# A change to a kernel

A Trainium2 kernel in Tile. Each change is traced through the code before it is run; then its result is given, and at the end why.

## The inputs

From the reference program:

~~~python
D_MODEL = 1024
BATCH = 1
SEQ = 512
DEPTH = 1
CHUNK = 64
EPS = 1e-6
A_HEADS = 8
A_DK = 128
A_DV = 128
A_QK = A_HEADS * A_DK
A_V = A_HEADS * A_DV
CONV_W = 4
CONV_CH = 2 * A_QK + A_V
B_HEADS = 8
B_DK = 128
B_DV = 128
B_K = B_HEADS * B_DK
B_V = B_HEADS * B_DV
IN_SPLITS = (A_QK, A_QK, A_V, A_HEADS, A_HEADS, A_V, B_K, B_V, B_K, B_V, D_MODEL, D_MODEL)
IN_WIDTH = 3 * A_QK + 2 * A_V + 2 * A_HEADS + 2 * B_K + 2 * B_V + 2 * D_MODEL
N_KEYS = 128
N_EXPERTS = N_KEYS * N_KEYS
P_HEADS = 8
P_DKEY = 256
P_DHALF = P_DKEY // 2
P_TOPK = 16
P_TOKEN_BLOCK = 128
kernel_name = 'hybrid_gdn_hgrn2_peer_block'
_drawn_inputs = setup_inputs
def setup_inputs(seed: int = 0) -> dict:
    key = jax.random.key(seed)
    ks = jax.random.split(key, 20)
    def nrm(k, shape, scale):
        return jax.random.normal(k, shape, jnp.float32) * scale
    x = nrm(ks[0], (BATCH, SEQ, D_MODEL), 1.0)
    norm1 = 1.0 + nrm(ks[1], (DEPTH, D_MODEL), 0.02)
    w_in = nrm(ks[2], (DEPTH, D_MODEL, IN_WIDTH), D_MODEL ** -0.5)
    conv_a = nrm(ks[3], (DEPTH, CONV_W, CONV_CH), CONV_W ** -0.5)
    a_log = jnp.log(jax.random.uniform(ks[4], (DEPTH, A_HEADS), jnp.float32, 1.0, 16.0))
    dt = jnp.exp(jax.random.uniform(ks[5], (DEPTH, A_HEADS), jnp.float32, math.log(1e-3), math.log(1e-1)))
    dt_bias = dt + jnp.log(-jnp.expm1(-dt))
    a_onorm = 1.0 + nrm(ks[6], (DEPTH, A_DV), 0.02)
    b_lower_bound = 1.0 + nrm(ks[7], (DEPTH + 1, B_K), 0.1)
    b_onorm = 1.0 + nrm(ks[8], (DEPTH, B_DV), 0.02)
    w_branch_a = nrm(ks[9], (DEPTH, A_V, D_MODEL), A_V ** -0.5)
    w_branch_b = nrm(ks[10], (DEPTH, B_V, D_MODEL), B_V ** -0.5)
    w_out = nrm(ks[11], (DEPTH, D_MODEL, D_MODEL), D_MODEL ** -0.5)
    norm2 = 1.0 + nrm(ks[12], (DEPTH, D_MODEL), 0.02)
    w_pq = nrm(ks[13], (DEPTH, D_MODEL, P_HEADS * P_DKEY), D_MODEL ** -0.5)
    sub_keys = nrm(ks[14], (DEPTH, 2, P_HEADS, N_KEYS, P_DHALF), P_DHALF ** -0.5)
    expert_u = nrm(ks[15], (DEPTH, N_EXPERTS, D_MODEL), D_MODEL ** -0.5)
    expert_v = nrm(ks[16], (DEPTH, N_EXPERTS, D_MODEL), P_HEADS ** -0.5)
    final_norm = 1.0 + nrm(ks[17], (D_MODEL,), 0.02)
    return {'x': x, 'norm1': norm1, 'w_in': w_in, 'conv_a': conv_a, 'a_log': a_log,
            'dt_bias': dt_bias, 'a_onorm': a_onorm, 'b_lower_bound': b_lower_bound,
            'b_onorm': b_onorm, 'w_branch_a': w_branch_a, 'w_branch_b': w_branch_b,
            'w_out': w_out, 'norm2': norm2, 'w_pq': w_pq, 'sub_keys': sub_keys,
            'expert_u': expert_u, 'expert_v': expert_v, 'final_norm': final_norm}
def setup_inputs(seed=0):
    import zlib
    import numpy as np
    out = dict(_drawn_inputs(seed))
    spreads = {}
    factors = {'a_onorm': 40.328,
     'b_lower_bound': 5.023,
     'b_onorm': 42.051,
     'final_norm': 23.588,
     'norm2': 14.812}
    for name, (base, spread) in spreads.items():
        noise = np.random.default_rng([zlib.crc32(name.encode()), seed]).standard_normal(out[name].shape)
        drawn = base * np.exp(spread * noise) if base else spread * noise
        out[name] = jnp.asarray(drawn.astype(out[name].dtype))
    for name, factor in factors.items():
        out[name] = (out[name] * factor).astype(out[name].dtype)
    return out
~~~

## The kernel

This version passes the check below. Parts that the changes do not touch are left out, as marked.

~~~python
import math
import numpy as np
from contextlib import ExitStack
import concourse.bass as bass
import concourse.tile as tile
from concourse import mybir
from concourse._compat import with_exitstack
F32 = mybir.dt.float32
F32R = mybir.dt.float32r
I32 = mybir.dt.int32
U32 = mybir.dt.uint32
U8 = mybir.dt.uint8
BF16 = mybir.dt.bfloat16
F16 = mybir.dt.float16
AF = mybir.ActivationFunctionType
OP = mybir.AluOpType
AX = mybir.AxisListType
PSUM = bass.MemoryType.PSUM
P = 128
T = 512
D = 1024
DC = D // P
H = 8
NC_ = T // P
NL = 7
EPS = 1e-6
NEG = -1e30
OFF = dict(a_q=0, a_k=1024, a_v=2048, a_beta=3072, a_alpha=3080, a_gate=3088, b_f=4112, b_i=5136,
           b_q=6160, b_gate=7184, g_a=8208, g_b=9232)
UW = 128
HEAD = ("a_k", "a_q", "b_q", "a_v", "b_f", "b_i", "b_gate", "a_gate")
ND = 384
NT = ND // P
NX = 16
NM = ND - NX
KP = 16
TB = 8
TS = 32
NPRE = 30
GSCALE = 32768.0
ABUF = 3
SUBN = 5
RB = dict(a_k=2, a_q=2, a_v=2, a_gate=2, b_f=2, b_q=2, b_i=2, b_gate=2)
WB = 3
PLB = 2
MMB = 2
G_UNITS = [(k, j) for k in ("g_a", "g_b") for j in range(8)]
GSPREAD = (4, 0, 1, 1, 0, 1, 0, 0)
NPROJ = 64 + 14
CT = 64
TAIL = 2
EARLY = 2
GPOS = 2
BIAS = (-600, -100, -50, 0, 0)
C4 = 4
NTWO = 4
SC1 = 9
W1 = 7
LB = 8
SC2 = 12
ACCV = (1, 2, 3, 4, 5, 6, 7)
HC = 8
HLIST = 17
DECODE = {1: (0, 1), 3: (2, 3), 5: (4, 5), 6: (6,)}
HEND = 3
HSTEP = 4
NDMA = 4
LISTS = (10, 26)
HSTART = 18
GPS = 4
ROWB = 5
LEAD = 3
LAG = 2
GB = 4
R1 = 2.66
R2 = 1.05
NCAND = 50
START = (16, 24, 29, 33, 36, 38, 40)
def unit_list():
    us = [(k, h) for h in range(8) for k in HEAD]
    us += [(k, j) for k in ("g_a", "g_b", "w_a", "w_b") for j in range(8)]
    us += [("w_out", j) for j in range(8)]
    us += [("w_pq", j) for j in range(16)]
    return us
UNITS = {u: i for i, u in enumerate(unit_list())}
def cmaj(v):
    return np.ascontiguousarray(v.reshape(-1, P).T)
def layout(inp):
    mats = {k: (inp["w_in"][0], o) for k, o in OFF.items()}
    mats["w_a"] = (inp["w_branch_a"][0], 0)
    mats["w_b"] = (inp["w_branch_b"][0], 0)
    mats["w_out"] = (inp["w_out"][0], 0)
    mats["w_pq"] = (inp["w_pq"][0], 0)
    wu = np.empty((len(UNITS), P, DC, UW), np.float32)
    for (k, j), i in UNITS.items():
        m, o = mats[k]
        wu[i] = m[:, o + j * UW:o + (j + 1) * UW].reshape(DC, P, UW).transpose(1, 0, 2)
    a = {}
    a["xT"] = np.ascontiguousarray(inp["x"][0].T.reshape(DC, P, T).transpose(1, 0, 2))
    a["wu"] = wu
    wab = inp["w_in"][0][:, OFF["a_beta"]:OFF["a_gate"]]
    a["wab"] = np.ascontiguousarray(wab.reshape(DC, P, 16).transpose(1, 0, 2))
    a["convw"] = np.ascontiguousarray(inp["conv_a"][0].reshape(4, 24, P).transpose(2, 1, 0))
    a["vecs"] = np.ascontiguousarray(np.concatenate(
        [cmaj(inp["norm1"][0]), cmaj(inp["norm2"][0]), cmaj(inp["final_norm"]),
         cmaj(inp["b_lower_bound"][0]), cmaj(inp["b_lower_bound"][1]),
         cmaj(inp["a_onorm"][0]), cmaj(inp["b_onorm"][0])], axis=1))
    a["subk"] = np.ascontiguousarray(inp["sub_keys"][0].transpose(3, 1, 0, 2).reshape(P, 16, P))
    a["norm2"] = np.ascontiguousarray(inp["norm2"][0])
    a["fnorm"] = np.ascontiguousarray(inp["final_norm"])
    u = inp["expert_u"][0]
    for k in ("u", "v"):
        e = inp["expert_" + k][0].reshape(P, P, D)
        a["e" + k] = np.ascontiguousarray(e.transpose(1, 0, 2)).reshape(P * P, D)
    a["eut"] = np.ascontiguousarray(u.reshape(P, P, DC, P).transpose(1, 3, 2, 0))
    a["rows"] = np.ascontiguousarray(np.concatenate([inp["a_log"], inp["dt_bias"]], axis=0))
    return a
class Flow:
    def __init__(self, nc):
        self.nc, self.pos = nc, 0
        self.eng, self.ready, self.used, self.slots, self.last = {}, {}, {}, {}, {}
        self.dma, self.ln = 0.0, False
        self.rounded, self.held = False, []
    def keys(self, ap):
        if hasattr(ap, "bass_ap"):
            ap = ap.bass_ap
        elif not hasattr(ap, "tensor"):
            return []
        if ap.tensor.space != bass.MemoryType.SB or not hasattr(ap.tensor, "tag"):
            return [(ap.tensor.name, 0)]
        dims = [list(d) for d in ap.ap]
        lo = ap.offset % dims[0][0] if dims[0][0] else ap.offset
        hi = lo + sum(max(d[0], 0) * (d[1] - 1) for d in dims[1:])
        return [(ap.tensor.name, q) for q in range(lo // 128, hi // 128 + 1)]
# ... lines 135 to 226 left out
    def wait(self, src, dst):
        if src == dst:
            return {"DVE": 127, "Pool": 96}.get(src, 0)
        return 900 if src == "dma" else 270 if dst == "PE" else 70 if src == "Pool" else 140 if src == "Activation" else 197
    def when(self, tiles):
        at = 0.0
# ... lines 233 to 244 left out
    def pe(self):
        return self.eng.get("PE", 0.0)
@with_exitstack
def build(ctx, tc, I, O):
    nc = tc.nc
    cst = ctx.enter_context(tc.tile_pool(name="cst", bufs=1))
    def mm(o, l, r, start=True, stop=True):
        nc.tensor.matmul(o, l, r, start=start, stop=stop)
    def act(o, i, f, **kw):
        nc.scalar.activation(o, i, f, **kw)
    vec, gps, pe = nc.vector, nc.gpsimd, nc.tensor
    def in_order(start):
        last = {}
        for ins in nc.cur_bb.bb.instructions[start:]:
            prev = last.get(ins.engine)
            if prev is not None:
                tc.add_manual_dep(ins, prev.name, mybir.DependencyInfo(
                    mybir.DependencyClass.NoSync, mybir.DependencyReason.DATA), reason="order")
            last[ins.engine] = ins
    mark = len(nc.cur_bb.bb.instructions)
    nc.scalar.preload_act_table_set("exp_and_others")
    vecs = cst.tile([P, 42], F32, name="vecs")
    nc.scalar.dma_start(vecs, I["vecs"])
    n1, n2, nf = vecs[:, 0:8], vecs[:, 8:16], vecs[:, 16:24]
    bl0, bl1 = vecs[:, 24:32], vecs[:, 32:40]
    aon, bon = vecs[:, 40:41], vecs[:, 41:42]
    convw = cst.tile([P, 24, 4], F32, name="convw")
    nc.scalar.dma_start(convw, I["convw"])
    rows = cst.tile([P, 2, 8], F32, name="rows")
    nc.scalar.dma_start(rows, I["rows"].partition_broadcast(P))
    ident = cst.tile([P, P], F32, name="ident")
    identb = cst.tile([P, P], BF16, name="identb")
    ut = cst.tile([P, P], F32, name="ut")
    neg = cst.tile([P, P], BF16, name="neg")
    ones2 = cst.tile([P, 2], F32, name="ones2")
    vec.memset(ones2, 1.0)
    onesm = cst.tile([P, P], F32, name="onesm")
    vec.memset(onesm, 1.0)
    mhalf = cst.tile([P, 32], F32, name="mhalf")
    vec.memset(mhalf, -0.5)
    sel32 = cst.tile([P, 32], BF16, name="sel32")
    sel4 = cst.tile([P, 4], BF16, name="sel4")
    id16 = cst.tile([32, 16, 16], F32, name="id16")
    minv = cst.tile([P, 16], F32, name="minv")
    idl = cst.tile([P, 32], F32, name="idl")
    mh = cst.tile([P, 5, NC_ * 16], U8, name="mh")
    lb2 = cst.tile([P, 8], F32, name="lb2")
    oml2 = cst.tile([P, 8], F32, name="oml2")
    noml2 = cst.tile([P, 8], F32, name="noml2")
    ci = cst.tile([P, P], I32, name="ci")
    ri = cst.tile([P, P], I32, name="ri")
    si = cst.tile([P, 32], I32, name="si")
    gps.iota(ci, pattern=[[1, P]], base=0, channel_multiplier=0)
    gps.iota(ri, pattern=[[0, P]], base=0, channel_multiplier=1)
# ... lines 299 to 306 left out
    i16 = cst.tile([32, 16, 16], F32, name="i16")
    gps.iota(i16, pattern=[[1, 16], [-1, 16]], base=0, channel_multiplier=0, allow_small_or_imprecise_dtypes=True)
    vec.tensor_scalar(id16, i16, 0.0, None, OP.is_equal)
    def late_constants(ini):
        mx = ini.tile([P, 8], F32, name="mx")
        e0 = ini.tile([P, 8], F32, name="e0")
        e1 = ini.tile([P, 8], F32, name="e1")
        vec.tensor_tensor(mx, bl0, bl1, OP.max)
        vec.tensor_tensor(e0, bl0, mx, OP.subtract)
        vec.tensor_tensor(e1, bl1, mx, OP.subtract)
        yield
        act(e0, e0, AF.Exp)
# ... lines 319 to 334 left out
        vec.tensor_scalar(rl, ri[:, 0:32], 31, None, OP.bitwise_and)
        vec.tensor_tensor(ge, rl, ci[:, 0:32], OP.is_gt)
        vec.tensor_tensor(le, rl, ci[:, 0:32], OP.is_lt)
        vec.tensor_tensor(idl, rl, ci[:, 0:32], OP.is_equal)
        vec.tensor_tensor(xi, rl, ci[:, 0:32], OP.bitwise_xor)
        for l in range(5):
            vec.tensor_scalar(sh, xi, l, None, OP.logical_shift_right)
            vec.tensor_scalar(lv, sh, 1, None, OP.is_equal)
            s = 1 << l
            if l == 4:
                vec.scalar_tensor_tensor(hv, lv, -1.0, ge, OP.mult, OP.mult)
                vec.tensor_copy(minv, hv[:, 0:16])
            vec.tensor_tensor(lv, lv, le, OP.mult)
            half = lv.rearrange("p (n u s) -> p n u s", u=2, s=s)[:, :, 1, :]
            for c in range(NC_):
                vec.tensor_copy(mh[:, l, c * 16:(c + 1) * 16].rearrange("p (n s) -> p n s", s=s), half)
    def rsq(out, ss, scale):
        n = out.shape[1]
        gps.tensor_scalar(out, ss, scale, EPS, OP.mult, OP.add)
        gps.tensor_tensor(out, out, mhalf[:, 0:n], OP.pow)
    def parts3(dst, src, scr):
        vec.tensor_copy(dst[:, 0, :], src)
        vec.tensor_tensor(scr, src, dst[:, 0, :], OP.subtract)
        vec.tensor_copy(dst[:, 1, :], scr)
        vec.tensor_tensor(dst[:, 2, :], scr, dst[:, 1, :], OP.subtract)
    dram = ctx.enter_context(tc.tile_pool(name="dram", bufs=1, space=bass.MemoryType.DRAM))
    x2D = dram.tile([T // P, P, D], F32, name="x2D")
    sgD = dram.tile([2, DC, P, T], F32, name="sgD")
    obD = dram.tile([H, P, T], F32, name="obD")
    gD = dram.tile([T // TS, P, P, TS], F32, name="gD")
    hxD = dram.tile([NX, D], F32, name="hxD")
    st1 = ctx.enter_context(ExitStack())
    x2pool = st1.enter_context(tc.tile_pool(name="x2pool", bufs=1))
    ogA = x2pool.tile([P, H, T], F32, name="ogA")
    x2T = ogA
    acc = x2pool.tile([P, T], F32, name="acc")
    wpool = st1.enter_context(tc.tile_pool(name="wpool", bufs=3))
    hpool = st1.enter_context(tc.tile_pool(name="hpool", bufs=1))
    hhi = hpool.tile([P, DC, T], F32R, name="hhi")
    hlo = hpool.tile([P, DC, T], F32R, name="hlo")
    st2 = st1.enter_context(ExitStack())
    def unscaled(src, g, c):
        act(hhi[:, c, :], src[:, c, :], AF.Copy, scale=g[:, c:c + 1])
        vec.scalar_tensor_tensor(hlo[:, c, :], src[:, c, :], g[:, c:c + 1], hhi[:, c, :].bitcast(F32), OP.mult, OP.subtract)
    def sumsq(src, c, pool, tag, bufs, eng=vec):
        sq = acc if c == 0 else pool.tile([P, T], F32, tag=tag, name="sq", bufs=bufs)
        act(sq, src[:, c, :], AF.Square)
        if c:
            eng.tensor_tensor(acc, acc, sq, OP.add)
    r4 = cst.tile([P, NC_], F32, name="r4")
    def token_scales(sums):
        for tt in range(NC_):
            mm(sums[:, 2 * tt:2 * tt + 2], acc[:, tt * P:(tt + 1) * P], ones2)
        vec.tensor_scalar(r4, sums[:, 0:8:2], 1.0 / D, EPS, OP.mult, OP.add)
        gps.tensor_tensor(r4, r4, mhalf[:, 0:NC_], OP.pow)
    def spread_scales(r, pool):
        rd = pool.tile([P, NC_, P], F32, tag="tmpP", name="rd", bufs=3)
        for tt in range(NC_):
            vec.tensor_scalar(rd[:, tt, :], ident, r4[:, tt:tt + 1], None, OP.mult)
            mm(r[:, tt * P:(tt + 1) * P], onesm, rd[:, tt, :])
    def scaled(src, g, c, r, t):
        vec.scalar_tensor_tensor(t, src[:, c, :], g[:, c:c + 1], r, OP.mult, OP.mult)
        return t
    def resplit(c, t):
        act(hhi[:, c, :], t, AF.Copy)
        (gps if c % 2 else vec).tensor_tensor(hlo[:, c, :], t, hhi[:, c, :].bitcast(F32), OP.subtract)
    hm = (hhi, hlo)
    ps = st2.enter_context(tc.tile_pool(name="ps", bufs=1, space=PSUM))
    order = []
    for h in range(H):
        us = [(k, h) for k in HEAD]
        for i in range(sum(GSPREAD[:h]), sum(GSPREAD[:h + 1])):
            us.insert(GPOS, G_UNITS[i])
        order += us
    order += G_UNITS[sum(GSPREAD):]
    order += [(k, j) for k in ("w_a", "w_b", "w_out") for j in range(DC)]
    N0 = len(order)
    for u in range(16):
        order.append(("w_pq", u))
        if u and u % 2 == 0 or u == 15:
            order.append(("u", (u - 1) // 2))
    order += [("u", b) for b in range(HC, NPRE)]
    raws, wts = {}, {}
    def w_load(src):
        raw = wpool.tile([P, DC, UW], F32, tag="wraw", name="wraw")
        nc.sync.dma_start(raw, src)
        return raw
    def w_split(raw, eng=gps):
        hi = wpool.tile([P, DC, UW], F32R, tag="whi", name="whi")
        lo = wpool.tile([P, DC, UW], F32R, tag="wlo", name="wlo")
        act(hi, raw, AF.Copy)
        if eng is None:
            act(lo, hi.bitcast(F32), AF.Copy, scale=-1.0)
            gps.dma_start(out=lo, in_=raw, accum_op=OP.add)
        else:
            eng.tensor_tensor(lo, raw, hi.bitcast(F32), OP.subtract)
        return hi, lo
    def w_raw(n):
        if n < len(order):
            kind, j = order[n]
            raws[n] = w_load(I["eut"][j] if kind == "u" else I["wu"][UNITS[kind, j]])
    def w_cut(n):
        if n < len(order):
            wts[n] = w_split(raws.pop(n), vec if n < 2 else gps if n < N0 + NDMA else None)
    def piece(p, w, c, m):
        whi, wlo = w
        mm(p, whi[:, c, :], m[0][:, c, :], c == 0, False)
        mm(p, wlo[:, c, :], m[0][:, c, :], False, False)
        mm(p, whi[:, c, :], m[1][:, c, :], False, c == DC - 1)
    def pst(tag, bufs, shape=(P, T)):
        return ps.tile(list(shape), F32, tag=tag, name=tag, bufs=bufs)
    flow = Flow(nc)
    with ExitStack() as ph:
        sb = ph.enter_context(tc.tile_pool(name="sb", bufs=1))
        def sbt(tag, bufs=1, shape=(P, T), dt=F32):
            return sb.tile(list(shape), dt, tag=tag, name=tag, bufs=bufs)
        xT = ogA
        raws[0] = wpool.tile([P, DC, UW], F32, tag="wraw", name="wraw")
        for c in range(DC):
            if c in (0, 2):
                cs = slice(2 * c, 2 * c + 4)
                nc.sync.dma_start(raws[0][:, cs, :], I["wu"][UNITS[order[0]]][:, cs, :])
            nc.sync.dma_start(xT[:, c, :], I["xT"][:, c, :])
        for n in range(1, 3):
            w_raw(n)
        wabr = sbt("wabr", 1, (P, DC, 16))
        nc.scalar.dma_start(wabr, I["wab"])
        pbuf = [sbt(f"P{s}", 1, (P, NC_, s)) for s in (32, 64)]
        beta, nbeta, nG, kds, gl, beG = [sbt(n, 1, (P, NC_, H)) for n in ("beta", "nbeta", "nG", "kds", "gl", "beG")]
        GT = sbt("GT", 1, (96, P), BF16)
        aT = sbt("aT")
        nbB = sbt("nbB", 1, (32, 16, H))
        bD = dram.tile([NC_, P, H], F32, name="bD")
        LD = [dram.tile([NC_, 16512], F32, name=f"LD{i}") for i in range(2)]
        XD = [dram.tile([NC_, 16512], F32, name=f"XD{i}") for i in range(2)]
        XTD = [dram.tile([NC_, 16512], F32, name=f"XTD{i}") for i in range(2)]
        def dfull(t):
            return t[:, 0:P * P].rearrange("c (i j) -> i c j", j=P)
        def ddiag(t):
            return t.rearrange("c k -> (c k)").rearrange("(b x) -> b x", x=2064)[:, 0:2048].rearrange(
                "b (i j) -> b i j", j=P)[:, :, 0:16]
        csl = [slice(c * P, (c + 1) * P) for c in range(NC_)]
        keep = sbt("keep")
        res = {}
        free = {k: 0 for k in HEAD}
        def drop(kind):
            free[kind] += 1
        def c3(t):
            return t.rearrange("p (c k) -> p c k", k=P)
        def bcc(t):
            return t[:, :, None].to_broadcast([P, NC_, P])
        def transpose4(src, pt, n=NC_):
            for c in range(n):
                pe.transpose(pt[:, csl[c]], src[:, csl[c]], ident)
            return pt
        def stat(pt, key):
            ss = sbt(key, 2, (P, NC_))
            for c in range(NC_):
                j = sbt("junk", 2, (P, P))
                act(j, pt[:, csl[c]], AF.Square, accum_out=ss[:, c:c + 1])
            return ss
        def setup():
            yield []
            wabh = sbt("wabh", 1, (P, DC, 16), F32R)
            wabl = sbt("wabl", 1, (P, DC, 16), F32R)
            act(wabh, wabr, AF.Copy)
            vec.tensor_tensor(wabl, wabr, wabh.bitcast(F32), OP.subtract)
            pab = pst("mC", 1)
            yield [wabl, hlo, pab]
            for c in range(DC):
                mm(pab[0:16, :], wabh[:, c, :], hhi[:, c, :], c == 0, False)
                mm(pab[0:16, :], wabl[:, c, :], hhi[:, c, :], False, False)
                mm(pab[0:16, :], wabh[:, c, :], hlo[:, c, :], False, c == DC - 1)
            abT = sbt("tmpA", 2)[0:16]
            vec.tensor_copy(abT, pab[0:16, :])
# ... lines 510 to 528 left out
            def fl(t):
                return t.rearrange("p c h -> p (c h)")
# ... lines 531 to 543 left out
            ptb = ps.tile([P, P], BF16, tag="mC", name="trb", bufs=1)
# ... lines 545 to 557 left out
        def branch_a1(h):
# ... lines 559 to 585 left out
            LT, AT = sbt("LT", 2), sbt("AT", 2)
# ... lines 587 to 636 left out
        def branch_a2(h):
# ... lines 638 to 640 left out
            X, XT = sbt("X"), sbt("XT")
# ... lines 642 to 695 left out
            S = None
            pvs = pst("mC", 1, (P, 4, P))
            def fresh(c):
                pv = pvs[:, c % 2 * 2:c % 2 * 2 + 2, :]
                mm(pv[:, 0, :], XT[:, csl[c]], vb[:, csl[c]], True, c == 0)
                return pv
            for c in range(NC_):
# ... lines 703 to 714 left out
                if c < NC_ - 1:
# ... lines 716 to 720 left out
                    S = S2
# ... lines 722 to 734 left out
        def branch_b(h):
# ... lines 736 to 739 left out
            def v4(t, s):
                return t.rearrange("p (n u s) -> p n u s", u=2, s=s)
            def level(l):
# ... lines 743 to 747 left out
                vec.tensor_tensor(z.rearrange("p (n s) -> p n s", s=2 * s), b.rearrange("p (n s) -> p n s", s=2 * s),
                                  ref.to_broadcast([P, n, 2 * s]), OP.subtract)
                act(z4[:, :, 0, :], z4[:, :, 0, :], AF.Exp, scale=-1.0)
                act(z4[:, :, 1, :], z4[:, :, 1, :], AF.Exp)
# ... lines 752 to 807 left out
            S = None
            for c in range(NC_):
# ... lines 810 to 817 left out
                if c < NC_ - 1:
# ... lines 819 to 823 left out
                    S = S2
# ... lines 825 to 834 left out
        def consume(kind, h, p):
            bufs = RB.get(kind)
            if kind in ("a_k", "a_q", "a_v"):
                ci = {"a_q": 0, "a_k": 8, "a_v": 16}[kind] + h
                t, y = sbt(kind, bufs), sbt("tmpP", 3)
                act(y, p, AF.Copy, scale=convw[:, ci, 3:4])
                act(t, p, AF.Copy)
                for k in (1, 2, 3):
                    yield
                    vec.scalar_tensor_tensor(y[:, k:], t[:, :T - k], convw[:, ci, 3 - k:4 - k], y[:, k:], OP.mult, OP.add)
                s = sbt("tmpP", 3)
                act(s, y, AF.Tanh)
                yield
                vec.scalar_tensor_tensor(t, s, 1.0, y, OP.add, OP.mult)
            elif kind in ("a_gate", "b_q"):
                t, y = sbt(kind, bufs), sbt("tmpP", 3)
                act(y, p, AF.Copy, scale=0.5)
                act(t, p, AF.Tanh, scale=0.5)
                yield
                vec.scalar_tensor_tensor(t, t, 1.0, y, OP.add, OP.mult)
            elif kind == "b_f":
                kT, lf, b = sbt("b_f", bufs), sbt("tmpP", 3), sbt("b", bufs)
                act(kT, p, AF.Tanh, scale=0.5)
                act(lf, kT, AF.Ln, scale=oml2[:, h:h + 1], bias=lb2[:, h:h + 1])
                yield
                vec.tensor_scalar(kT, kT, noml2[:, h:h + 1], oml2[:, h:h + 1], OP.mult, OP.add)
                yield
                vec.tensor_tensor_scan(b, keep, lf, 0.0, OP.mult, OP.add)
                t = kT, b
            elif kind == "b_i":
                t = sbt("b_i", bufs)
                act(t, p, AF.Copy)
            elif kind == "b_gate":
                t = sbt("b_gate", bufs)
                act(t, p, AF.Tanh, scale=0.5)
                yield
                vec.tensor_scalar(t, t, 1.0, bon, OP.add, OP.mult)
            else:
                t = sbt("tmpP", 3)
                act(t, p, AF.Tanh, scale=0.5)
                nc.sync.dma_start(sgD["ab".index(kind[-1]), h], t)
                return
            res[kind, h] = t
        def rescaled(kind, h, p):
            t = sbt("tmpA", 2)
            vec.tensor_tensor(t, p, rs, OP.mult)
            yield from consume(kind, h, t)
        def chain(branch):
            for h in range(H):
                yield from branch(h)
        def allowed(kind, h):
            return kind not in HEAD or free[kind] >= h + 1 - RB[kind]
        def projections():
            def some():
                while late:
                    if next(late[0], True) is None:
                        return
                    late.pop(0)
            for n, (kind, h) in list(enumerate(order[:NPROJ]))[NF:]:
                while not allowed(kind, h):
                    some()
                    yield [None]
                p = pst("mm", MMB)
                yield [wts[n][0], wts[n][1], p]
                w_raw(n + 3)
                w_cut(n + WB - 1)
                for c in range(DC):
                    piece(p, wts[n], c, hm)
                    some()
                    if n < NF + NTWO:
                        some()
                    if c < DC - 1:
                        yield []
                wts.pop(n)
                late.append(consume(kind, h, p))
                if n >= NPROJ - 1:
                    while late:
                        some()
        NF = 5
        for t in pbuf:
            gps.memset(t, 0.0)
        gps.memset(keep, 1.0)
        gps.memset(keep.rearrange("p (c k) -> p c k", k=P)[:, :, 0:1], 0.0)
        first = [pst("iv", 1, (P, 2, NC_, 64)).rearrange("p a b c -> p (a b c)"), pst("poB", 1),
                 pst("pl", PLB), pst("pl", PLB), pst("mm", MMB)]
        lbs = late_constants(sb)
        def squares(c):
            sumsq(xT, c, sb, "tmpP", 3, vec if c in ACCV else gps)
        raw = raws.pop(0)
        wts[0] = [wpool.tile([P, DC, UW], F32R, tag="w" + k, name="w" + k) for k in ("hi", "lo")]
        for c in range(DC):
            if c in (0, 2):
                cs = slice(2 * c, 2 * c + 4)
                act(wts[0][0][:, cs, :], raw[:, cs, :], AF.Copy)
                vec.tensor_tensor(wts[0][1][:, cs, :], raw[:, cs, :], wts[0][0][:, cs, :].bitcast(F32), OP.subtract)
            unscaled(xT, n1, c)
            piece(first[0], wts[0], c, hm)
            if c == W1:
                w_cut(1)
        w_cut(2)
        w_raw(3)
        sums = pst("mA", 1)
        r = pst("mC", 1)
        rs = sbt("tmpB", 3)
        t = None
        for k in range((NF - 1) * DC):
            n, c = 1 + k // DC, k % DC
            if n > NF - 3:
                c, n = divmod(k - (NF - 3) * DC, 2)
                n += NF - 2
            piece(first[n], wts[n], c, hm)
            if k < DC:
                squares(k)
            if k >= LB:
                next(lbs, None)
            if k == SC1:
                token_scales(sums)
                w_cut(3)
                w_raw(4)
            if k == SC2:
                spread_scales(r, sb)
                act(rs, r, AF.Copy)
                late = [rescaled(*order[n], first[n]) for n in range(NF)]
                pair = late.pop(0), late.pop(0)
                late.insert(0, late.pop())
                next(pair[0])
                w_cut(4)
                w_raw(5)
                next(pair[0])
                for _ in range(8):
                    for g in pair:
                        next(g, None)
            if n == NF - 1:
                t2 = scaled(xT, n1, c, rs, sbt("tmpP", 3))
                if c:
                    resplit(c - 1, t)
                t = t2
            if n == NF - 1 and c == 0:
                w_cut(5)
                w_raw(6)
        resplit(DC - 1, t)
        w_cut(6)
        w_raw(7)
        for n in range(NF):
            wts.pop(n)
        chains = [[g, [], i] for i, g in enumerate((setup(), chain(branch_a2), chain(branch_a1), chain(branch_b), projections()))]
        def at(needs):
            tiles = []
            for t in needs:
                t = res.get(t) if isinstance(t, (tuple, str)) else t
                if t is None:
                    return None
                tiles += list(t) if isinstance(t, tuple) else [t]
            return flow.when(tiles)
        for ch in chains:
            ch[1] = next(ch[0])
        flow.note()
        while chains:
            best = None
            for k, ch in enumerate(chains):
                when = at(ch[1])
                if when is not None:
                    when = max(when, flow.pe()) + BIAS[ch[2]]
                    if best is None or when < best[0]:
                        best = when, ch
            best[1][1] = next(best[1][0], None)
            if best[1][1] is None:
                chains.remove(best[1])
            flow.note()
            for ch in chains:
                if ch[1] == [None]:
                    ch[1] = next(ch[0])
    with ExitStack() as ph:
        sb = ph.enter_context(tc.tile_pool(name="sb2", bufs=1))
        def sbt(tag, bufs=1, shape=(P, T), dt=F32):
            return sb.tile(list(shape), dt, tag=tag, name=tag, bufs=bufs)
        mA = sbt("mA", 1, (P, DC, T))
        mhi = sbt("mhi", 1, (P, DC, T), F32R)
        mlo = sbt("mlo", 1, (P, DC, T), F32R)
        ohi = sbt("ohi", 1, (P, DC, T), F32R)
        olo = sbt("olo", 1, (P, DC, T), F32R)
        def split(src, hi, lo, eng=vec):
            act(hi, src, AF.Copy)
            eng.tensor_tensor(lo, src, hi.bitcast(F32), OP.subtract)
        sgs, xrs = {}, {}
        def early(n):
            kind, j = order[n]
            if kind in ("w_a", "w_b"):
                sgs[n] = sbt("sg", 3)
                nc.sync.dma_start(sgs[n], sgD["ab".index(kind[-1]), j])
            elif kind == "w_out":
                xrs[n] = sbt("xr", 3)
                nc.sync.dma_start(xrs[n], I["xT"][:, j, :])
        def take(n, kind, j, p):
            if kind[0] == "g":
                t = sbt("sg", 3)
                act(t, p, AF.Tanh, scale=0.5)
                nc.sync.dma_start(sgD["ab".index(kind[-1]), j], t)
            elif kind == "w_a":
                vec.scalar_tensor_tensor(mA[:, j, :], sgs.pop(n), 1.0, p, OP.add, OP.mult)
            elif kind == "w_b":
                sg = sgs.pop(n)
                vec.scalar_tensor_tensor(sg, sg, 1.0, p, OP.add, OP.mult)
                vec.tensor_tensor(sg, sg, mA[:, j, :], OP.add)
# ... lines 1039 to 1044 left out
        last, obs = None, {}
        for n in range(NPROJ, N0):
            kind, j = order[n]
            if kind == "w_a" and j == 0:
                for c in range(DC):
                    obs[c] = sbt("ob", DC)
                    nc.sync.dma_start(obs[c], obD[c])
            w_raw(n + 3)
            w_cut(n + WB - 1)
            early(n + 2)
            if last is not None:
# ... lines 1056 to 1058 left out
            for c in range(DC):
                piece(p, wts[n], c, m)
                if order[n + 1] == ("w_a", 0):
                    split(ogA[:, c, :], ohi[:, c, :], olo[:, c, :], gps if c % 2 else vec)
                if kind == "w_a" and j == 1:
                    split(obs.pop(c), hhi[:, c, :], hlo[:, c, :], gps if c % 2 else vec)
            wts.pop(n)
            last = n, kind, j, p
        take(*last)
    st2.close()
    hk = ctx.enter_context(tc.tile_pool(name="hk", bufs=1))
    h2g = hk.tile([P, D], F32, name="h2g")
    eidx = hk.tile([P, H * KP], I32, name="eidx")
    gg = hk.tile([P, H * KP], F32, name="gg")
    ex = hk.tile([P, H * KP], I32, name="ex")
    eidx2 = hk.tile([P, KP], I32, name="eidx2")
    gg2 = hk.tile([P, KP], F32, name="gg2")
    selx = hk.tile([P, P], F32, name="selx")
    hext = hk.tile([P, NPRE - 10, ND], F32, name="hext")
    slots = [hext[:, i, :] for i in range(NPRE - 10)]
    gps.memset(hext[:, :, NM:ND], 0.0)
    slots += [x2T.rearrange("p c t -> p (c t)")[:, i * ND:(i + 1) * ND] for i in range(10)]
    psh = ctx.enter_context(tc.tile_pool(name="psh", bufs=2, space=PSUM))
    def u_mm(uh, ul, p=None, part=(0, 3 * DC)):
        p = psh.tile([P, ND], F32, tag="h", name="h") if p is None else p
        for i in range(*part):
            c, k = divmod(i, 3)
            mm(p[:, 0:NM], (uh, ul, uh)[k][:, c, :], (hhi, hhi, hlo)[k][:, c, 0:NM], i == 0, i == 3 * DC - 1)
        return p
    def u_act(b, p):
        act(slots[b % NPRE][:, 0:NM], p[:, 0:NM], AF.Gelu)
    def i_next(n):
        w_raw(n + 3)
        w_cut(n + 2)
        return wts.pop(n)
    MW = 8704
    stage = hk.tile([P, MW], F32, name="stage")
    def cut(o, n, i=0):
        return stage[:, o + i * n:o + (i + 1) * n]
    hps = {}
    def h_mm(b, part=(0, 3 * DC)):
        if part[0] == 0:
            hps[b] = None, i_next(order.index(("u", b)))
        p, w = hps[b]
        hps[b] = u_mm(*w, p, part), w
    def h_act(b):
        if b in hps:
            u_act(b, hps.pop(b)[0])
    with ExitStack() as ph:
        rt = ph.enter_context(tc.tile_pool(name="rt", bufs=1))
        def rtile(tag, shape, dt=F32, bufs=1):
            return rt.tile([P] + list(shape), dt, tag=tag, name=tag, bufs=bufs)
        def top16(cols):
            for src, scr, val, idx in cols:
                vec.max(val[:, 0:8], src)
            for src, scr, val, idx in cols:
                vec.max_index(idx[:, 0:8], val[:, 0:8], src)
            for src, scr, val, idx in cols:
                vec.match_replace(scr, val[:, 0:8], src, -3.0e38)
            for src, scr, val, idx in cols:
                vec.max(val[:, 8:16], scr)
            for src, scr, val, idx in cols:
                vec.max_index(idx[:, 8:16], val[:, 8:16], scr)
        NTT = T // P
# ... lines 1123 to 1129 left out
        def decode(hs):
            m = len(hs) * NTT
            def row(tag, bufs=1):
                return rtile("%s%d" % (tag, m), (m, KP), BF16, bufs)
            pos, af, bf = row("pos"), row("af", 2), row("bf", 2)
            vec.tensor_copy(pos, bi[:, hs[0]:hs[0] + len(hs)].rearrange("p h t k -> p (h t) k"))
            vec.tensor_scalar(af, pos, float(NCAND - 9), 0.0, OP.subtract, OP.max)
            vec.tensor_tensor(bf, pos, af, OP.subtract)
            last = 0
            for st in START + (NCAND - 8,):
# ... lines 1140 to 1142 left out
                if st in START:
                    vec.scalar_tensor_tensor(af, pos, float(st), af, OP.is_ge, OP.add)
                vec.tensor_tensor(bf, bf, step, OP.subtract)
                last = st
            return {h: (af[:, i * NTT:(i + 1) * NTT], bf[:, i * NTT:(i + 1) * NTT]) for i, h in enumerate(hs)}
        def match(h, w, pf):
            tib = cut(6144, 512, 2 * w + h % 2).bitcast(BF16).rearrange("p (t k a) -> p t k a", k=KP, a=16)
            act(tib, ti[:, w, h, :, :, None].to_broadcast([P, NTT, KP, 16]), AF.Copy)
            oh = rtile("oh%d" % w, (NTT, 16, KP), BF16, 2)
            vec.tensor_tensor(oh, pf[:, :, None, :].to_broadcast([P, NTT, 16, KP]),
                              io16[:, None, :, :].to_broadcast([P, NTT, 16, KP]), OP.is_equal)
            return oh, tib
        def weigh(m, eng):
            eng.tensor_tensor(m[0], m[0], m[1], OP.mult)
        def total(h, w, m, eng):
            oh, n = m[0], 8
            while n > 1:
                eng.tensor_tensor(oh[:, :, 0:n, :], oh[:, :, 0:n, :], oh[:, :, n:2 * n, :], OP.add)
                n //= 2
            eng.tensor_tensor(key[w][:, :, h, :], oh[:, :, 0, :], oh[:, :, 1, :], OP.add)
        with ExitStack() as p2:
            ps = p2.enter_context(tc.tile_pool(name="ps3", bufs=1, space=PSUM))
            sb = p2.enter_context(tc.tile_pool(name="sb3", bufs=1))
# ... lines 1166 to 1168 left out
            def scores_mm(u):
                qT = qts.pop(u)
                pt = ps.tile([P, T], F32, tag="mB", name="sc", bufs=1)
                for tt in range(NTT):
                    mm(pt[:, tt * P:(tt + 1) * P], qT[:, tt * P:(tt + 1) * P], subk[:, u, :])
                scs[u] = cut(5120, T, u % 2)
                act(scs[u], pt, AF.Copy)
            def scores(u):
                h, w = divmod(u, 2)
                if u not in scs:
                    scores_mm(u)
                sc = scs.pop(u)
                if w == 0:
                    tvs[h] = rtile("tv", (2, NTT, KP), bufs=2)
                top16([(sc[:, tt * P:(tt + 1) * P], rtile("scr", (P,), bufs=4), tvs[h][:, w, tt, :], ti[:, w, h, tt, :])
                       for tt in range(NTT)])
            first = [ps.tile([P, T], F32, tag=k, name=k, bufs=2) for k in ("tr", "mm", "mm")]
            sums = ps.tile([P, 8], F32, tag="tr", name="sums", bufs=2)
            r = ps.tile([P, T], F32, tag="mB", name="r", bufs=1)
            w_raw(N0 + 3)
            w_cut(N0 + 2)
            nc.sync.dma_start(subk, I["subk"])
            nc.sync.dma_start(h2g, I["norm2"].partition_broadcast(P))
            for u in range(3):
                for c in range(DC):
                    piece(first[u], wts[N0 + u], c, hm)
                    if u == 0 and c == 4:
                        token_scales(sums)
                        gps.iota(io16, pattern=[[1, 16], [0, 16]], base=0, channel_multiplier=0,
                                 allow_small_or_imprecise_dtypes=True)
                        gps.iota(iov, pattern=[[1, P], [0, 2]], base=0, channel_multiplier=0,
                                 allow_small_or_imprecise_dtypes=True)
                        w_raw(N0 + 4)
                        w_cut(N0 + 3)
                    if u == 1 and c == 1:
                        spread_scales(r, sb)
                        rs = rtile("rs", (T,))
                        act(rs, r, AF.Copy)
                if u == 1:
                    for k in range(2):
                        qts[k] = cut(4096, T, k)
                        vec.tensor_tensor(qts[k], first[k], rs, OP.mult)
                    scores_mm(0)
            t = None
            for c in range(DC):
                t2 = scaled(x2T, n2, c, rs, cut(6144, T, c % 4))
                if c:
                    resplit(c - 1, t)
                t = t2
                if c == C4:
                    w_raw(N0 + 5)
                    w_cut(N0 + 4)
                if c == 5:
                    scores_mm(1)
            resplit(DC - 1, t)
            xo = [None]
            def residual(i):
                tt, q = divmod(i, 2)
                if q == 0:
                    xo[0] = sb.tile([P, D], F32, tag="xo", name="xo", bufs=2)
                pt = ps.tile([P, T], F32, tag="tr", name="tr", bufs=2)
# ... lines 1230 to 1234 left out
                if i == 2 * NT - 1:
                    t = sb.tile([P, D], F32, tag="xo", name="hx", bufs=2)
# ... lines 1237 to 1241 left out
            def queries(n, u):
                if u < 3:
                    if u == 2:
                        qts[u] = cut(4096, T, u % 2)
                        vec.tensor_tensor(qts[u], first[u], rs, OP.mult)
                    wts.pop(n)
                    return
                w = i_next(n)
                p = ps.tile([P, T], F32, tag="mm", name="mm", bufs=2)
# ... lines 1251 to 1254 left out
            def pairs(h):
# ... lines 1256 to 1268 left out
                top16([(cand[:, tt, :], rtile("scr2", (NCAND,), bufs=4), bv[:, h, tt, :], bi[:, h, tt, :])
                       for tt in range(NTT)])
            for n, (kind, j) in list(enumerate(order))[N0:]:
                if kind == "u":
                    if j >= HC:
# ... lines 1274 to 1300 left out
            def fill(n=1):
                for _ in range(n):
                    if nxt[0] < HSTART:
                        h_mm(nxt[0])
                        h_act(nxt[0] - 1)
                        nxt[0] += 1
# ... lines 1307 to 1331 left out
        rt = ph.enter_context(tc.tile_pool(name="rt2", bufs=1))
        ps = ph.enter_context(tc.tile_pool(name="ps4", bufs=1, space=PSUM))
        def lists(tt):
            pt = ps.tile([P, 4, P], F32, tag="tr", name="tr", bufs=1)
# ... lines 1336 to 1346 left out
            act(g2[:, 0, :], pt[:, 2, :], AF.Copy, scale=GSCALE)
            vec.scalar_tensor_tensor(g2[:, 1, :], pt[:, 2, :], GSCALE, g2[:, 0, :], OP.mult, OP.subtract)
            return it, g2
        NS = NM // TB
        chosen, hots = {}, {}
        parts = {}
        def factors(n):
            tt, t0 = divmod(n * CT, P)
            it, g2 = chosen[tt]
            CP = CT // 2
            hi = rtile("hi", (CP, 16, 2), F16, bufs=2)
            lg = rtile("lg", (3, CP, 8, 2), F16, bufs=2)
            lo = lg[:, 2]
            def pair(src, m):
                return src.rearrange("p (n u) -> p n u", u=2)[:, :, None, :].to_broadcast([P, CP, m, 2])
            def hot(o, src, vals, m):
                vec.tensor_tensor(o, pair(src[:, t0:t0 + CT], m), vals[:, None, :, :].to_broadcast([P, CP, m, 2]), OP.is_equal)
            hot(hi, it[:, 1, :], iov[:, 0:P:8, :], 16)
            hot(lo, it[:, 2, :], iov[:, 0:8, :], 8)
            for q in range(2):
                vec.tensor_tensor(lg[:, q], lo, pair(g2[:, q, t0:t0 + CT], 8), OP.mult)
            parts[n] = hi, lg
        def one_hots(s):
# ... lines 1370 to 1374 left out
            TP = TB // 2
            A = rtile("A", (TP, P, 2), F16, bufs=ABUF)
# ... lines 1377 to 1387 left out
        def spread(s):
# ... lines 1389 to 1392 left out
            for t in range(0, TB, 4):
                pg = ps.tile([P, 4, P], F32, tag="g", name="g", bufs=GPS)
# ... lines 1395 to 1400 left out
            if (t0 + TB) % TS == 0 or s == NS - 1:
                n = 16 if s == NS - 1 else P
                nc.scalar.dma_start(gD[t0 // TS][:, 0:n], gt[0][:, 0:n])
        vec.tensor_tensor(ga, bv, bv[:, :, :, 0:1].to_broadcast([P, H, NTT, KP]), OP.subtract)
        act(ga, ga, AF.Exp)
        sm = rtile("sm", (H, NTT))
# ... lines 1407 to 1450 left out
    with ExitStack() as ph:
        ps = ph.enter_context(tc.tile_pool(name="ps5", bufs=1, space=PSUM))
        sb = ph.enter_context(tc.tile_pool(name="sb5", bufs=1))
        def sbt(tag, shape, dt=F32, bufs=2):
            return sb.tile([P] + list(shape), dt, tag=tag, name=tag, bufs=bufs)
        py = [ps.tile([P, T], F32, tag="y%d" % i, name="y%d" % i, bufs=1) for i in range(2 * NT)]
# ... lines 1457 to 1460 left out
        NA = ND // TS
        NK = H * KP + KP
        def gather(k):
            r = sbt("row", (D,), bufs=ROWB)
            kk = k % NK
            at = eidx[:, kk:kk + 1] if kk < H * KP else eidx2[:, kk - H * KP:kk - H * KP + 1]
            gps.indirect_dma_start(out=r, out_offset=None, in_=I["eu" if k < NK else "ev"],
                                   in_offset=bass.IndirectOffsetOnAxis(ap=at, axis=0))
            return r
# ... lines 1470 to 1484 left out
        NU = P - NPRE
        def quota(i):
            if i <= 0:
                return 0
            n = min(i, NU)
            return min(2 * NK, int(n * R1) + int(math.ceil(max(i - NU, 0) * R2)))
        vraw, uraw, gbs, vs, ws, us, hp, rws = {}, {}, {}, {}, {}, {}, {}, {}
        def g_load(i, eng):
            if i % GB == 0:
                gb = cut(3072, NA * GB * TS, i // GB % 2).rearrange("p (a n t) -> p a n t", n=GB, t=TS)
                eng.dma_start(gb.rearrange("p a n t -> p a (n t)"),
                              gD[0:NA, :, i:i + GB, :].rearrange("a p n t -> p a (n t)"))
                gbs[i // GB] = gb
        def v_load(i):
            if i < P - TAIL:
                vraw[i] = cut(0, D, i % 3)
            else:
                vraw[i] = wpool.tile([P, DC, UW], F32, tag="wraw", name="wraw").rearrange("p a b -> p (a b)")
            nc.sync.dma_start(vraw[i], I["ev"][i * P:(i + 1) * P, :])
        def y_part(i, tt, q):
            (vh, vl), (wh, wl) = vs[i], ws[i]
            o, ts_, ds_ = py[2 * tt + q], slice(tt * P, (tt + 1) * P), slice(q * T, (q + 1) * T)
            mm(o, wh[:, ts_], vh[:, ds_], i == 0, False)
            mm(o, wh[:, ts_], vl[:, ds_], False, False)
            mm(o, wl[:, ts_], vh[:, ds_], False, i == P - 1)
        def y_mm(i):
            for tt in range(NT):
                for q in range(2):
                    y_part(i, tt, q)
            vs.pop(i), ws.pop(i)
        def prep(m, between=None):
# ... lines 1516 to 1520 left out
            else:
                vh, vl, w = [wpool.tile([P, DC, UW], F32R, tag=k, name=k).rearrange("p a b -> p (a b)")
# ... lines 1523 to 1532 left out
            if m < NU:
                us[m] = w_split(uraw.pop(m), vec)
            if between is not None:
                consume(between, rws.pop(between))
            vec.tensor_tensor(wl, hg, wh.bitcast(F32), OP.subtract)
            vec.tensor_tensor(vl, vr, vh.bitcast(F32), OP.subtract)
            vs[m], ws[m] = (vh, vl), (wh, wl)
        xr = {}
        def x_load(tt):
            xr[tt] = sbt("row", (D,), bufs=ROWB)
            nc.sync.dma_start(xr[tt], x2D[tt])
        halves = [slice(0, T), slice(T, D)]
        def norm(tt, before=None):
            r, ss, rs = xr[tt], cut(8448, 2, tt), cut(8456, 1, tt)
            for q, ds_ in enumerate(halves):
                vec.tensor_tensor(r[:, ds_], r[:, ds_], yg[:, ds_] if tt == NT else py[2 * tt + q], OP.add)
# ... lines 1549 to 1551 left out
                if q == 0:
                    if tt != NT - 1:
                        gps.tensor_tensor(r[:, ds_], r[:, ds_], fn[:, ds_], OP.mult)
                    gps.tensor_scalar(ss[:, 0:1], ss[:, 0:1], D * EPS, None, OP.add)
            gps.tensor_tensor(rs, ss[:, 0:1], ss[:, 1:2], OP.add)
            gps.tensor_tensor(rs, rs, mhalf[:, 0:1], OP.pow)
            if tt == NT - 1:
                finish(before)
                for ds_ in halves:
                    vec.tensor_tensor(r[:, ds_], r[:, ds_], fn[:, ds_], OP.mult)
        def finish(tt):
            r, rs = xr[tt], cut(8456, 1, tt)
            for q, ds_ in enumerate(halves):
                if q == 0:
                    act(r[:, ds_], r[:, ds_], AF.Copy, scale=rs)
                elif tt != NT - 1:
                    vec.scalar_tensor_tensor(r[:, ds_], r[:, ds_], rs, fn[:, ds_], OP.mult, OP.mult)
                else:
                    vec.tensor_scalar(r[:, ds_], r[:, ds_], rs, None, OP.mult)
                (nc.scalar if tt == NT - 1 and q == 0 else nc.sync).dma_start(O["out"][tt * P:(tt + 1) * P, ds_], r[:, ds_])
        for i in range(-LEAD, P):
# ... lines 1573 to 1620 left out
        before = NT
# ... lines 1622 to 1631 left out
_INS = ["xT", "wu", "wab", "convw", "vecs", "subk", "norm2", "fnorm", "eu", "ev", "eut", "rows"]
def kernel(**inputs):
    import concourse.bacc as bacc
    from concourse.bass_utils import run_bass_kernel_spmd
    arrays = layout({k: np.asarray(v) for k, v in inputs.items()})
    nc = bacc.Bacc("TRN2", target_bir_lowering=False, num_devices=1)
    I = {k: nc.dram_tensor(k, arrays[k].shape, mybir.dt.from_np(arrays[k].dtype), kind="ExternalInput").ap() for k in _INS}
    O = {"out": nc.dram_tensor("out", (T, D), F32, kind="ExternalOutput").ap()}
    with tile.TileContext(nc) as tc:
        build(tc, I, O)
    r = run_bass_kernel_spmd(nc, [arrays], core_ids=[0])
    return r.results[0]["out"].reshape(1, T, D)
~~~

## The check

Each version is built for the chip and then run in the instruction-level simulator with its race detector on. The run must end, and the outputs must be finite and agree with the reference within bounds. A version can fail by a data race, a semaphore race, a deadlock, NaN or inf, wrong values, a read of memory that it has not written, or a refusal by the build. The simulator fills memory that was never written with NaN and refuses most reads of bytes that still belong to an earlier tile. Tile gives a tile its slot at its first write; tiles of one tag take their slots in the order in which the code first writes them, while other ready work may be reordered; a deadlock over slots is found when the kernel is built.

## Change 1, to the kernel above

~~~diff
--- before.py
+++ after.py
@@ -65,6 +65,7 @@
 HEND = 3
 HSTEP = 4
 NDMA = 4
+NF = 5
 LISTS = (10, 26)
 HSTART = 18
 GPS = 4
@@ -395,9 +396,9 @@
     def scaled(src, g, c, r, t):
         vec.scalar_tensor_tensor(t, src[:, c, :], g[:, c:c + 1], r, OP.mult, OP.mult)
         return t
-    def resplit(c, t):
+    def resplit(c, t, engs=(vec, gps)):
         act(hhi[:, c, :], t, AF.Copy)
-        (gps if c % 2 else vec).tensor_tensor(hlo[:, c, :], t, hhi[:, c, :].bitcast(F32), OP.subtract)
+        engs[c % 2].tensor_tensor(hlo[:, c, :], t, hhi[:, c, :].bitcast(F32), OP.subtract)
     hm = (hhi, hlo)
     ps = st2.enter_context(tc.tile_pool(name="ps", bufs=1, space=PSUM))
     order = []
@@ -435,7 +436,7 @@
             raws[n] = w_load(I["eut"][j] if kind == "u" else I["wu"][UNITS[kind, j]])
     def w_cut(n):
         if n < len(order):
-            wts[n] = w_split(raws.pop(n), vec if n < 2 else gps if n < N0 + NDMA else None)
+            wts[n] = w_split(raws.pop(n), vec if n < NF + 2 else gps if n < N0 + NDMA else None)
     def piece(p, w, c, m):
         whi, wlo = w
         mm(p, whi[:, c, :], m[0][:, c, :], c == 0, False)
@@ -910,7 +911,6 @@
                 if n >= NPROJ - 1:
                     while late:
                         some()
-        NF = 5
         for t in pbuf:
             gps.memset(t, 0.0)
         gps.memset(keep, 1.0)
@@ -945,12 +945,15 @@
             piece(first[n], wts[n], c, hm)
             if k < DC:
                 squares(k)
+            if k == 6:
+                w_cut(3)
+                w_raw(4)
             if k >= LB:
                 next(lbs, None)
             if k == SC1:
                 token_scales(sums)
-                w_cut(3)
-                w_raw(4)
+                w_cut(4)
+                w_raw(5)
             if k == SC2:
                 spread_scales(r, sb)
                 act(rs, r, AF.Copy)
@@ -958,21 +961,18 @@
                 pair = late.pop(0), late.pop(0)
                 late.insert(0, late.pop())
                 next(pair[0])
-                w_cut(4)
-                w_raw(5)
                 next(pair[0])
-                for _ in range(8):
-                    for g in pair:
-                        next(g, None)
             if n == NF - 1:
-                t2 = scaled(xT, n1, c, rs, sbt("tmpP", 3))
+                t2 = scaled(xT, n1, c, rs, sbt("z", 2))
                 if c:
-                    resplit(c - 1, t)
+                    resplit(c - 1, t, (vec, vec))
                 t = t2
+                for g in pair:
+                    next(g, None)
             if n == NF - 1 and c == 0:
                 w_cut(5)
                 w_raw(6)
-        resplit(DC - 1, t)
+        resplit(DC - 1, t, (vec, vec))
         w_cut(6)
         w_raw(7)
         for n in range(NF):
~~~

### Trace

1. Diff by hunk.
 - `NF = 5` becomes a module constant.
 - `resplit` takes `engs=(vec, gps)` and indexes `engs[c % 2]`.
 - `w_cut` uses `vec` for `n < NF + 2`, so units 0 to 6. This concerns tags `whi`, `wlo` (3 slots each).
 - The local `NF = 5` goes.
 - `w_cut(3)`, `w_raw(4)` run at `k == 6`; `w_cut(4)`, `w_raw(5)` at `k == SC1` (9). Tags `wraw`, `whi`, `wlo`.
 - At `k == SC2` (12) the cut of unit 4 and the eight-round drain of `pair` go; two `next(pair[0])` stay.
 - `scaled` writes to tag `z` (2 slots) instead of `tmpP`; `resplit` is called with `(vec, vec)`; each `n == NF - 1` trip runs one round of `pair`.

2. Names. `w_cut`, `projections` and the priming loop read `NF`; with the assignment inside `build` removed, all resolve to the module's 5. Had the local stayed, `build` would only have shadowed it, so nothing printed depends on the old one. `vec` and `gps` are bound before `def resplit`, so the defaults evaluate. The later caller `resplit(c - 1, t)` gets vec for even c and gps for odd c, the previous rule.

3. Loop map. `(NF - 1) * DC` is 32 trips. k 0..7 give n=1, k 8..15 give n=2. For k≥16, `divmod(k - 16, 2)` and `n += 3`: k=16 is (n=3, c=0), k=17 is (4,0), k=18 (3,1), and k=31 (4,7). The body for `n == NF - 1` runs at k=17, 19, ..., 31, which is 8 trips.

4. Raw slots (3). raw0, raw1, raw2 take slots 0, 1, 2. `w_raw(3)` takes slot 0 after the unit 0 reads (`act` and `vec.tensor_tensor` on `raw`). Does the earlier `w_raw(4)` at k=6 land on raw1 unread? `w_cut(1)` ran at `c == W1` (7) in the first loop, so its reads precede. `w_raw(5)` at k=9 takes raw2's slot, read by `w_cut(2)` before the loop. `w_raw(6)` at k=17 takes raw3's slot, read at k=6. `w_raw(7)` after the loop takes raw4's slot, read at k=9. Each `raws.pop(n)` finds its entry: raws[3] set before the loop, raws[4] at k=6 for k=9, raws[5] at k=9 for k=17, raws[6] at k=17 for the end.

5. Cut slots (3). wts 0, 1, 2 fill them. `w_cut(3)` at k=6 reuses unit 0's pair; all unit 0 pieces were issued in the first loop, so its release is ahead in program order. `w_cut(4)` at k=9 reuses unit 1's pair: the last unit 1 piece is k=7. A cut of 4 at k=6 would have come before that piece, but it is at 9. `w_cut(5)` at k=17 reuses unit 2, last read at k=15. `w_cut(6)` reuses unit 3, last read at k=30. First uses are wts[3] at k=16 and wts[4] at k=17, both after their cuts. There is no cycle over slots here.

6. Engine of the cut. `vec.tensor_tensor(lo, raw, hi.bitcast(F32), OP.subtract)` on SBUF operands writing an F32R tile is the same form as units 0 and 1 used. All three tiles are full 128-partition tiles, so the two SBUF inputs start in one quadrant and the hang clause for differing quadrants has no case. Units from 7 and below `N0 + NDMA` still take gps, and `projections` starts with `w_cut(7)` at n=5.

7. Does `pair` finish? The order for head 0: `us.insert(GPOS, ...)` four times gives a_k, a_q, g_a3, g_a2, g_a1, g_a0, ... So pair is a_k and a_q. `rescaled` to its first yield, then four more steps: three yields in the shift loop, one after Tanh, then the end; 5 calls. Pair[0] has 2 at k=12, then ends in round 3 (k=21). Pair[1] takes rounds 1 to 5 (k=17..25). `next(g, None)` absorbs exhaustion. `res["a_k", 0]` and `res["a_q", 0]` are set before the chains start. `pair` is bound at k=12, before k=17.

8. Slots of `tmpP` (3) under the new interleave. The squares end at k=7. After them come rd (k=12), y0 (k=12), y1 (round 1), s0 (round 2), s1 (round 4). Taking rd's slot as the base: s0 needs rd freed, and its matmuls were issued at k=12. s1 needs y0 freed: y0's last read is `vec.scalar_tensor_tensor(t, s, 1.0, y, ...)` in round 3. Had s1 come before that, a stall would follow; round 4 is after. `tmpA` gets one tile each from pair[0] and pair[1], 2 slots, both read by `act` in the same step.

9. Tag `z`. t for c=0 in slot 0, c=1 in slot 1, c=2 in slot 0 again. Is t(0) read by then? At the c=1 trip `resplit(0, t)` is emitted after `scaled(1)`; at the c=2 trip `scaled` comes after that. For c=7, t(5)'s reads were emitted at c=6. The final `resplit(7)` reads t(7). The tile is written by `scaled` before any read. The printed part of `level` uses a tile named `z`, but its allocation line is left out, so whether it shares this tag and count is not guessed at. At most 4 KiB is added, and the total cannot be formed from the printed lines.

10. `hhi`, `hlo` overwritten while still needed? `resplit(c-1)` at trip c runs after pieces 3 and 4 at c-1 (k=16+2(c-1) and the next). Unit 2 ended at k=15, units 0 and 1 earlier. The readers are all issued first, and Tile orders the write after them. hlo odd slices on vec instead of gps keep the same bytes, full-partition operands and F32 view.

11. PSUM. `first[1]` (tag `poB`) is now read at k=17 instead of k=12. The eight tiles are iv, poB, pl×2, mm×2, mA, mC: 8 banks. No new tile is allocated until the chains, so the later read meets no reuse; `r` is still read by `act(rs, r, AF.Copy)` at k=12. A vec read of `first[1]` alongside PE pieces into `first[3]` or `first[4]` is in different banks, which the Trainium skill's page on PSUM requires of two engines at once.

12. `rs` (tag `tmpB`, written at k=12) is read by `scaled`, `pair` and the `late` list [4, 2, 3], which is consumed in `projections` as earlier. `Flow` timing may choose another chain order; `note` is left out. `allowed` still bounds the head tiles by `free`.

13. Weighing. No fault follows from the printed lines. The riskiest new access is the `scaled` write into the 2-slot `z` ring with `pair` running between on `tmpP`; `resplit(c - 1, t, (vec, vec))` before the next `scaled`, and the round 3 read of y0 before s1 in round 4, close it. The forecast is a pass, with leftover risk in the unseen `z` allocation and the changed chain order.

Verdict before the run: it passes the check (chance of passing: 86 in 100).

### Result

The version passed the check. It also gave the right result on a Trainium2 chip.

## Why change 1 passed

A near version deadlocked:

~~~text
DeadlockException: Deadlock detected!
Tile tmpP_381 (needed by I-382, InstTensorScalarPtr from kernel.py::397) is waiting for a slot of tag 'tmpP' (without tag= or offset=, a tile's tag is its name) of pool 'sb' (bufs=3); all of that tag's slots are held by tmpP_341, tmpP_360, tmpP_366.
If the tiles on a line above must be live at the same time, raise bufs= for their tag or give some of them another tag.
  line 1640, in kernel: with tile.TileContext(nc) as tc:
~~~

From that version to this one:

~~~diff
--- before.py
+++ after.py
@@ -964,5 +964,5 @@
                 next(pair[0])
             if n == NF - 1:
-                t2 = scaled(xT, n1, c, rs, sbt("tmpP", 3))
+                t2 = scaled(xT, n1, c, rs, sbt("z", 2))
                 if c:
                     resplit(c - 1, t, (vec, vec))
~~~

The weakest place is the trip where `scaled` now runs between rounds of `pair`. `resplit(c - 1, t, (vec, vec))` is emitted only after the next `scaled`, so two scaled tiles are live together, while the `pair` generators hold their own `tmpP` tiles.

`sbt("z", 2)` keeps it right. `z` takes two tiles, and the tile for c=0 has been read by `resplit` before `scaled` for c=2. `tmpP` then carries only rd, y0, y1, s0, s1: s0 takes rd's slot, and s1 takes y0's, last read in round 3.

The near version wrote the scaled tile in `tmpP` with 3 slots, giving the order rd, y0, t0, y1, t1. y1 takes rd's slot; t1 then meets y0, t0 and y1. y0 and y1 are read in later rounds, and t0 by `resplit(0)`, emitted after t1. The message agrees: tmpP_381, needed by a write in `scaled`, waits while tmpP_341, tmpP_360 and tmpP_366 hold all slots. It prints ids only, so the mapping to y0, t0 and y1 is likely, not shown.

The rule, from the message and the check's statement on slots, is that a tile waits for a free slot of its tag. Before the change, `pair` was drained before the first `scaled`, which protected the `tmpP` ring.

The trace in hindsight. Steps 8 and 9 decided it: they ran both rings by hand, found y0's last read in round 3 before s1 in round 4, and put `resplit(0)` before the c=2 `scaled`. One number is false, in step 11: "The eight tiles are iv, poB, pl×2, mm×2, mA, mC". The printed code makes seven there, since `first` holds one `mm`; eight is the slot count with MMB = 2. Step 9 left open the unseen `z` line in `level`, and step 12 the unseen `note`; the pass settles that both were harmless here.

To carry over. When a generator's steps are moved between loop trips that keep a tile until the next trip, list the first writes and last reads of each shared tag in emission order and compare the live tiles with its slot count.
